# A change to a kernel

A Trainium2 kernel in raw Bass. Each change is traced through the code before it is run; then its result is given, and at the end why.

## The inputs

From the reference program:

~~~python
D_MODEL = 1024
BATCH = 1
SEQ = 128
DEPTH = 2
DEC_BATCH = 1
DEC_SEQ = 128
PAST_LEN = 128
GRID_W = 64
D_RWKV = 512
RWKV_HEAD = 64
N_RWKV_HEADS = D_RWKV // RWKV_HEAD
LORA_W = 64
LORA_A = 64
LORA_G = 128
RWKV_COLS = (D_RWKV, D_RWKV, D_RWKV, LORA_W, LORA_W, LORA_A, LORA_A, LORA_G)
D_RWKV_PROJ = 3 * D_RWKV + 2 * LORA_W + 2 * LORA_A + LORA_G
DECAY_SCALE = math.exp(-0.5)
GN_EPS = 64e-5
D_HYENA = 512
HYENA_ORDER = 2
HYENA_EMB = 33
HYENA_BANDS = (HYENA_EMB - 1) // 2
HYENA_HIDDEN = 64
HYENA_SHORT = 3
HYENA_FAST_DECAY = 0.3
HYENA_SLOW_DECAY = 1.5
HYENA_TARGET = 1e-2
D_HYENA_PROJ = (HYENA_ORDER + 1) * D_HYENA
N_BRANCH = 2
D_IN_PROJ = D_RWKV_PROJ + D_HYENA_PROJ + N_BRANCH * D_MODEL
D_FF = 2816
N_EXPERTS = 8
TOP_K = 2
D_FF_EXPERT = 1408
N_DENSE = (DEPTH + 1) // 2
N_MOE = DEPTH // 2
N_MOD = 6
DEEPNORM_ALPHA = (2 * DEPTH) ** 0.25
DEEPNORM_BETA = (8 * DEPTH) ** -0.25
LN_EPS = 1e-5
POS_BASE = 10000.0
N_KEYS = 48
~~~

The reference program's inputs, by name, type and shape:

~~~text
x_prompt: float32 [1, 128, 1024]
x_sample: float32 [1, 128, 1024]
c: float32 [1, 1024]
state_wkv: float32 [1, 2, 2, 8, 64, 64]
c_ctx: float32 [1024]
w_ada: float32 [2, 1024, 6144]
b_ada: float32 [2, 6144]
w_in: float32 [2, 1024, 5504]
rwkv_mu: float32 [2, 2, 1920]
rwkv_w0: float32 [2, 2, 512]
rwkv_w2: float32 [2, 2, 64, 512]
rwkv_a0: float32 [2, 2, 512]
rwkv_a2: float32 [2, 2, 64, 512]
rwkv_g2: float32 [2, 128, 512]
rwkv_k_k: float32 [2, 512]
rwkv_k_a: float32 [2, 512]
rwkv_r_k: float32 [2, 8, 64]
rwkv_gn_w: float32 [2, 512]
rwkv_gn_b: float32 [2, 512]
hy_conv_w: float32 [2, 3, 1536]
hy_conv_b: float32 [2, 1536]
hy_f1: float32 [2, 33, 64]
hy_fb1: float32 [2, 64]
hy_f2: float32 [2, 64, 64]
hy_fb2: float32 [2, 64]
hy_f3: float32 [2, 64, 2048]
hy_skip: float32 [2, 2, 512]
w_pa: float32 [2, 512, 1024]
w_pb: float32 [2, 512, 1024]
w_o: float32 [2, 1024, 1024]
ln_g: float32 [2, 2, 1024]
ln_b: float32 [2, 2, 1024]
ffn_w_in: float32 [1, 1024, 5632]
ffn_w_out: float32 [1, 2816, 1024]
router_w: float32 [1, 1024, 8]
router_b: float32 [1, 8]
exp_w_in: float32 [1, 8, 1024, 2816]
exp_w_out: float32 [1, 8, 1408, 1024]
~~~

## The kernel

This version passes the check below. Parts that the changes do not touch are left out, as marked.

~~~python
import math
from contextlib import ExitStack
import numpy as np
import concourse.bass as bass
from concourse import mybir
F32 = mybir.dt.float32
F32R = mybir.dt.float32r
I32 = mybir.dt.int32
U8 = mybir.dt.uint8
ALU = mybir.AluOpType
ACT = mybir.ActivationFunctionType
AX = mybir.AxisListType
# ... lines 13 to 15 left out
T = 128
G = 2
TOK = G * T
LAYERS = 2
DR = 512
NH, HD = 8, 64
RB = 15
HB = 12
GB = 16
D_IN = (RB + HB + GB) * P
DECAY_SCALE = math.exp(-0.5)
GN_EPS = 64e-5
LN_EPS = 1e-5
ALPHA = (2 * LAYERS) ** 0.25
D_FF = 2816
FF_E = 1408
NE = 8
WIDE = 3
SMALL = NE - WIDE
ORDER = [0, 1, 3, 4, 5, 6, 7, 2]
CHUNKS = [512, 512, 384]
EMB, HID = 33, 64
RING = 3
ADA = 6 * D // 256
ADA_HEAD = 2 * D // 256
EARLY = ADA_HEAD - 2
ADA_GROUPS = [(0, 0, ADA_HEAD), (0, ADA_HEAD, ADA), (1, 0, ADA_HEAD), (1, ADA_HEAD, ADA)]
TILE = 2048
LEVELS = 7
FIRST_LEVEL, REFINE = 4, 4 + LEVELS
NREF = 2
OUTPUT = REFINE + 1 + 2 * NREF
STEPS = OUTPUT + 2
# ... lines 49 to 54 stand in the diff
ROW_AT, NROW = {}, 0
for _name, _n in ROWS:
    ROW_AT[_name] = NROW
    NROW += _n
def shape_constants():
    i = np.arange(P)
    s, t = i[:, None], i[None, :]
    j = np.arange(T + 1)[None, :]
    tri = np.stack([(s < j) * 1.0 - (s < T // 2), (s >= j) * 1.0 - (s >= T // 2)], 1)
    ang = 2 * np.pi * (s * t % 256) / 256
    nyq = (-1.0) ** i
    cos_a, sin_a = np.cos(ang), np.sin(ang)
    cos_b, sin_b = cos_a.copy(), -sin_a
    cos_b[:, 0] = nyq
    sin_b = sin_b.copy()
    sin_b[:, 0] = nyq
    inv_c, inv_s = 2 * cos_a / 256, -2 * sin_a / 256
    inv_c[0, :] = 1 / 256
    inv_s[0, :] = nyq / 256
    dft = np.stack([cos_a, cos_b, sin_a, sin_b, inv_c, inv_s], 1)
    masks = np.zeros((P, 2, 4, P))
    for d, (strict, incl) in enumerate((((s < t), (s <= t)), ((s > t), (s >= t)))):
        for m, w in enumerate((strict, incl, strict, incl)):
            masks[:, d, m] = w
    level = np.zeros((P, 2, LEVELS, P))
    for lv in range(LEVELS):
        h = 1 << lv
        same = s // (2 * h) == t // (2 * h)
        level[:, 0, lv] = same & ((s // h) % 2 == 0) & ((t // h) % 2 == 1)
        level[:, 1, lv] = same & ((s // h) % 2 == 1) & ((t // h) % 2 == 0)
    lin = np.linspace(0.0, 1.0, T, dtype=np.float32)
    f = np.linspace(1e-4, 15, 16, dtype=np.float32)
    a = np.float32(2 * math.pi / T) * np.arange(T, dtype=np.float32)[:, None] * f
# ... lines 88 to 95 left out
    head = (s // HD == t // HD) * 1.0
    f4 = lambda x: np.ascontiguousarray(x, dtype=np.float32)
    return {"c_ident": f4(np.eye(P)), "c_tri": f4(tri), "c_dft": f4(dft), "c_masks": masks.astype(np.uint8), "c_level": level.astype(np.uint8),
            "c_feats": f4(feats.T), "c_window": f4(np.stack([window, window_b], 1)), "c_pos": f4(pos),
            "c_head": f4(np.stack([head, head / HD], 1)),
            "c_rank": f4(np.broadcast_to(NE - np.arange(NE), (P, NE))),
            "c_moe": f4(np.concatenate([s < t, np.broadcast_to(t + 1.0, (P, P)), np.broadcast_to(np.arange(NE), (P, NE)),
                                        np.ones((P, NE))], 1))}
def group_of(l, j):
    return next(g for g, (m, first, end) in enumerate(ADA_GROUPS) if m == l and first <= j < end)
def group_tiles(g):
    l, first, end = ADA_GROUPS[g]
    return [(l, j) for j in range(first, end)]
def wide(e):
    return e < WIDE
def place(e):
    return ORDER.index(e)
def schedule():
    sched = [("cond",)]
    for j in range(ADA_HEAD):
        sched.append(("ada", 0, j))
        sched += {0: [("bias",)], EARLY - 1: [("consts",), ("params", 0), ("first_turn",), ("row", 0, 0)],
                  EARLY: [("row", 0, 1)]}.get(j, [])
    sched += [("line", 0), ("turn", 0), ("col", 0), ("barrier",)]
    def norm(l, w, turned):
        items = [("gates", l, w), ("resid", l, w, 0), ("z", l, w, 0), ("resid", l, w, 1), ("z", l, w, 1)]
        if turned:
            items += [("ht", *turned, 0), ("ht", *turned, 1), ("ht_done", *turned)]
        return items + [("affine", l, w)]
    sched += [("ht", 0, 0, 0), ("ht", 0, 0, 1), ("ht_done", 0, 0)]
    for l in range(LAYERS):
        sched += [("in", l, i) for i in range(3)] + [("sine", l, 0), ("in", l, 3), ("sine", l, 1), ("in", l, 4), ("keys", l)]
        sched += [("in", l, 5), ("key_norms", l), ("in", l, 6), ("kk_scale", l)]
# ... lines 129 to 139 stand in the diff
            for m, j in [behind.pop(0) for _ in range(gaps[i - 8])]:
# ... lines 141 to 152 stand in the diff
            for b in range(8):
                if clock - b * HALF not in CLOCK_OF:
                    continue
                sched.append(("scan", l, b, CLOCK_OF.index(clock - b * HALF)))
                slot += 1
                given += room[CLOCK_OF.index(clock - b * HALF)]
                sched += [item for due, item in pending if due <= slot]
                pending = [(due, item) for due, item in pending if due > slot]
                while given * len(fill) // slots > used:
                    piece, after = fill[used]
                    early = [item for due, item in pending if needed(piece, item)]
                    sched += early
                    pending = [entry for entry in pending if entry[1] not in early]
                    sched.append(piece)
# ... lines 167 to 175 stand in the diff
        if l % 2 == 0:
            sched += [("pair", l, i, 0) for i in range(11)] + [("down", l, 0)]
        else:
            sched += [("router", l)]
            for q, e in enumerate(ORDER):
                before = ORDER[q - 1] if q else 0
                after = ORDER[q + 1] if q + 1 < NE else 0
                if wide(e):
                    for i in range(6):
                        sched.append(("pair", l, i, e))
                        if q == 0:
                            sched.append(("prep", l, i))
                        elif i == 0 and not wide(before):
                            sched.append(("scatter", before))
                    for i in range(6):
                        sched.append(("xdown", l, i, e))
                        if i in (2, 4) and not wide(after):
                            sched.append(("gather", after, i // 2 - 1))
                    continue
                extra = {m: [] for m in range(18)}
                extra[1] += [("silu", e, 0)] + ([] if wide(before) else [("scatter", before)])
                extra[3].append(("hid", e, 0))
                extra[5].append(("silu", e, 1))
                extra[7].append(("hid", e, 1))
                extra[9] += [("silu", e, 2), ("turnh", e, 0)]
                extra[10].append(("turnh", e, 1))
                extra[11].append(("hid", e, 2))
                extra[12].append(("turnh", e, 2))
                if not wide(after):
                    extra[14].append(("gather", after, 0))
                    extra[16].append(("gather", after, 1))
                extra[17].append(("scaled", e))
                for m in range(18):
                    sched += [("stile", l, m, e)] + extra[m]
        sched += norm(l, 1, (l + 1, 0) if l + 1 < LAYERS else None)
    sched.append(("barrier",))
    tiles = []
    for what, *a in sched:
        if what in ("in", "ada") or what == "part" and a[2] == 0:
            tiles.append(("ada" if what == "ada" else "in", a[0], a[1], 0))
        elif what == "conv" and a[1] == 0:
            tiles.append(("in", a[0], 21, 0))
# ... lines 218 to 225 left out
        elif what == "xdown":
            tiles.append(("down", *a))
        elif what == "stile":
            l, m, e = a
            tiles.append((("sg", "su")[m // 2 % 2], l, m // 4 * 2 + m % 2, e) if m < 12 else ("sd", l, m - 12, e))
    return sched, tiles
# ... lines 232 to 237 left out
class Steps:
# ... lines 239 to 243 left out
    def wait_for(self, other, value):
        self.also.append((other, value))
# ... lines 246 to 251 left out
def build(nc, A, y_prompt, y_sample, new_state):
    ctx = ExitStack()
    with ctx:
# ... lines 255 to 327 left out
        LANE, LANES = 6400, 11776 + 2 * (FILL_TO - 14) * TOK
# ... lines 329 to 413 left out
        sched, tiles = schedule()
        NT = len(tiles)
        number = {t: n for n, t in enumerate(tiles)}
# ... lines 417 to 422 left out
        for t in tiles:
            split_no.append(k)
# ... lines 425 to 429 left out
        def split(n):
            return not opening(tiles[n])
        def tile_width(n):
            kind, l, i, e = tiles[n]
            if kind == "in" and i == 7:
                return (KB, P)
            if kind == "ada" or kind == "in":
                return (KB, 256)
            if kind in ("gate", "up"):
                return (KB, 256 if l % 2 == 0 or i < 5 else P)
            if kind in ("pa", "pb"):
                return (4, 512)
            if kind in ("sg", "su"):
                return (4, CHUNKS[i // 2])
            if kind in ("down", "sd") and l % 2 == 1 and i == 5:
                return (1, D)
            return (2, D)
        def half_view(tensor, slot, n, half):
            kind, l, i, e = tiles[n]
            k, w = tile_width(n)
            if kind in ("sg", "su"):
                return tensor[:, slot, half * 1024:half * 1024 + 1024].rearrange("p (k w) -> p k w", k=2)[:, :, 0:w]
            if kind == "sd":
# ... lines 453 to 461 left out
        def tile_source(n, expert=None):
            kind, l, i, e = tiles[n]
            k, w = tile_width(n)
            if kind == "ada":
                src = A["w_ada"][l, :, i * 256:(i + 1) * 256]
            elif kind == "in":
                b = in_blocks(i)[0]
                src = A["w_in"][l, :, b * P:b * P + w]
            elif kind in ("pa", "pb"):
                src = A["w_" + kind][l, :, i * 512:(i + 1) * 512]
            elif kind == "o":
                src = A["w_o"][l, i * 256:(i + 1) * 256, :]
            elif kind in ("gate", "up"):
                half = D_FF if l % 2 == 0 else FF_E
                c = (kind == "up") * half + i * 256
                src = (A["ffn_w_in"][l // 2] if l % 2 == 0 else A["exp_w_in"][l // 2, expert])[:, c:c + w]
            elif kind in ("sg", "su"):
                c = (kind == "su") * FF_E + i // 2 * 512
                src = A["exp_w_in"][l // 2, expert][i % 2 * 512:i % 2 * 512 + 512, c:c + w]
            else:
                src = (A["ffn_w_out"][l // 2] if l % 2 == 0 else A["exp_w_out"][l // 2, expert])[i * 256:i * 256 + k * P, :]
            if kind == "sd" and k == 1:
                return src.rearrange("p (k w) -> p k w", k=2)
            return src.rearrange("(k p) w -> p k w", p=P)
        def in_scan(kind, i):
            return kind == "in" and 8 <= i < FILL_TO
        reader = []
        for kind, l, i, e in tiles:
            ends = kind == "ada" and i + 1 == ADA_GROUPS[group_of(l, i)][2]
            reader.append({"ada": "dve" if ends else None, "in": "act" if i >= 14 else "dve", "gate": "act", "up": "dve"}.get(kind))
        read_no = [sum(r == reader[n] for r in reader[:n + 1]) for n in range(NT)]
        bank_of, last_in_bank = [None] * NT, [None] * NT
        u, held = 0, {}
        for n, (kind, l, i, e) in enumerate(tiles):
# ... lines 496 to 504 stand in the diff
                u += 1
            if reader[n]:
                held[bank_of[n]] = n
        def group_end(g):
            l, first, end = ADA_GROUPS[g]
            return number["ada", l, end - 1, 0]
        pairs = [t[1:] for t in tiles if t[0] == "gate"]
        pair_no = {t: u for u, t in enumerate(pairs)}
        def act_reads_through(l):
            return read_no[max(n for n, t in enumerate(tiles) if t[0] == "gate" and t[1] == l)]
        def dve_reads_through(l):
            return read_no[max(n for n, t in enumerate(tiles) if t[0] == "up" and t[1] == l)]
        def behind_norm(i):
            l, w = divmod(i, 2)
            return number[("o", l, 3, 0) if w == 0 else ("down", l, 10 if l % 2 == 0 else 5, 0 if l % 2 == 0 else ORDER[-1])] + 2
        def moe(n):
            return tiles[n][0] in ("sg", "su", "sd") or tiles[n][0] in ("gate", "up", "down") and tiles[n][1] % 2 == 1
        moe_first = next(n for n in range(NT) if moe(n))
        small_tiles = [n for n in range(NT) if tiles[n][0] in ("sg", "su", "sd")]
        small_no = {n: q for q, n in enumerate(small_tiles)}
        def small_tile(e, m):
            return small_tiles[18 * (e - WIDE) + m]
        def slot_before(n):
            return next(q for q in range(n - 1, -1, -1) if split(q) and split_no[q] == split_no[n] - 2)
        def slot_free(engine, n, half):
            old = slot_before(n)
            if old in small_no and half == 0:
                engine.wait_ge(ev("half_done"), small_no[old] + 1)
            else:
                engine.wait_ge(tile_done, old + 1)
        flat = lambda x: x.rearrange("p a t -> p (a t)")
        act_read = sem("act_read")
        dve_read = sem("dve_read")
        barriers, seen = {}, 0
        for at_, item in enumerate(sched):
            barriers[at_] = seen
            seen += item[0] == "barrier"
        first_of = {}
        for at_, item in enumerate(sched):
            first_of.setdefault(item, at_)
        def barrier_after(item):
            return barriers[first_of[item]] + 1
# ... lines 547 to 549 left out
        def ev(name):
            if name not in E:
                E[name] = sem(name)
            return E[name]
# ... lines 554 to 569 left out
        def _(sp):
            for q, n in enumerate(order):
                if q >= RING:
                    old = order[q - RING]
                    if split(old):
# ... lines 575 to 671 left out
        def _(pe):
            mm = pe.matmul
            def ready(n):
                if split(n):
# ... lines 676 to 679 left out
            def bank_free(n):
                old = last_in_bank[n]
                if old is not None:
                    pe.wait_ge(act_read if reader[old] == "act" else dve_read, read_no[old])
            def product(n, hi, lo, part=0, parts=1):
                kind, l, i, e = tiles[n]
# ... lines 686 to 691 left out
                for b, kb in work[len(work) * part // parts:len(work) * (part + 1) // parts]:
                    out = PS[:, bank_of[n], b * TOK:(b + 1) * TOK]
# ... lines 694 to 715 left out
            def ada(l, j):
# ... lines 717 to 723 left out
                for kb in range(KB):
                    strip = slice(32 * (kb % 4), 32 * (kb % 4) + 32)
                    last = mm(PS[strip, bank_of[n], 0:256], CONDP[:, kb, at_:at_ + 32], w[:, kb, :],
                              start=j == first and kb < 4, stop=j + 1 == end and kb >= 4, skip_group_check=True)
                last.then_inc(tile_done, 1)
            def turn(g):
# ... lines 730 to 733 left out
                for b in range(2):
                    last = mm(PS[:, bank_of[n], 256 + 32 * b:288 + 32 * b], ADAR[:, b * P:(b + 1) * P], SEL[:, :],
# ... lines 736 to 902 left out
            def gn(l, part):
# ... lines 904 to 910 left out
                    pe.wait_ge(ev("gn_dve"), 6 * l + 1)
                    pe.wait_ge(ev("gn_act"), 5 * l + 1)
                    head_rows(TMP, 1, 2).then_inc(ev("gn_ps"), 1)
                elif part == 2:
                    pe.wait_ge(ev("gn_act"), 5 * l + 4)
                    head_sums(TMP3, 0, 6).then_inc(ev("gn_ps"), 1)
                else:
                    pe.wait_ge(ev("gn_dve"), 6 * l + 4)
                    head_spread(2).then_inc(ev("gn_ps"), 1)
            def sine(l, part):
                if part == 0:
                    mm(PS[0:HID, 6, 0:T], F1[:, :], FEATS[:, :], start=True, stop=True).then_inc(ev("filter_ps"), 1)
                else:
                    pe.wait_ge(ev("sines_done"), 2 * l + 1)
                    mm(PS[0:HID, 7, 0:T], F2[:, :], HD1[:, :], start=True, stop=True).then_inc(ev("filter_ps"), 1)
            def filt(l, part):
                if part in (0, 1):
                    if part == 0:
                        pe.wait_ge(f3_in, 32 * (l + 1))
                        pe.wait_ge(ev("sines_done"), 2 * l + 2)
                    else:
                        pe.wait_ge(ev("gn_dve"), 6 * l + 6)
                    for q in range(2):
                        last = mm(PS[:, (4 if part == 0 else 2) + q, :], HD2[:, :], F3[:, 2 * part + q, :], start=True, stop=True)
                    last.then_inc(ev("filter_ps"), 1)
                else:
                    o = part - 2
                    first, third = ((4, 6), (2, 7))[o]
                    pe.wait_ge(ev("filter_dve"), 4 * l + o + 3)
                    if o == 0:
                        pe.wait_ge(ev("gn_dve"), 6 * l + 5)
                    mm(PS[:, first, :], DFT[:, 0, :], HS[:, 2 * o, :], start=True, stop=True)
                    mm(PS[:, first + 1, :], DFT[:, 1, :], HS[:, 2 * o, :], start=True, stop=True)
# ... lines 944 to 949 stand in the diff
                    if o:
                        pe.wait_ge(ev("gated"), 2 * l + g + 1)
                    own = bank_of[number["in", l, 21, 0]]
                    bank = own if o and g else 1 - own
                    if g and not o:
                        pe.wait_ge(ev("zT"), 4 * l + 1)
                    elif g:
                        pe.wait_ge(act_read, read_no[number["in", l, 21, 0]])
                    for b in range(4):
                        last = pe.transpose(PS[:, bank, b * P:(b + 1) * P], HY[:, b, g * T:(g + 1) * T], IDENT[:, :])
                    last.then_inc(ev("zT_ps"), 1)
            def conv(l, o):
                i = l * 2 + o
                if o:
                    turn_z(l, o)
                else:
                    pe.wait_ge(ev("kf"), 4 * l + 4)
                for g in range(G):
                    pe.wait_ge(ev("zT"), 2 * i + g + 1)
                    mm(PS[:, 4 + 2 * g, :], DFT[:, 0, :], ZT[:, g, :], start=True, stop=True)
                    mm(PS[:, 5 + 2 * g, :], DFT[:, 3, :], ZT[:, g, :], start=True, stop=True).then_inc(ev("zF"), 1)
                if o == 0:
                    product(number["in", l, 21, 0], HTH, HTL, 0, 2)
                for g in range(G):
                    pe.wait_ge(ev("spectrum"), 2 * i + g + 1)
                    for b in range(4):
                        out, c = PS[:, 2 + g, b * P:(b + 1) * P], slice(b * P, (b + 1) * P)
                        mm(out, PAB[:, g, 0, c], DFT[:, 4, :], start=True, stop=False)
                        mm(out, CT1[:, g, c], DFT[:, 4, :], start=False, stop=False)
                        mm(out, PAB[:, g, 1, c], DFT[:, 5, :], start=False, stop=False)
                        last = mm(out, CT2[:, g, c], DFT[:, 5, :], start=False, stop=True)
                    last.then_inc(ev("conv_ps"), 1)
                if o == 0:
                    product(number["in", l, 21, 0], HTH, HTL, 1, 2)
            def merge(l, i):
# ... lines 985 to 987 left out
                for x, (kind, hi, lo) in enumerate((("pa", YAH, YAL), ("pb", YBH, YBL))):
                    n = number[kind, l, i, 0]
# ... lines 990 to 1094 left out
            def gather(e, part):
# ... lines 1096 to 1099 left out
                elif j == 0:
                    before = ORDER[place(e) - 1]
                    pe.wait_ge(act_read, read_no[number["gate", LAYERS - 1, 5, before]])
                    pe.wait_ge(dve_read, read_no[number["up", LAYERS - 1, 5, before]])
# ... lines 1104 to 1115 left out
            def stile(l, m, e):
                n, j = small_tile(e, m), e - WIDE
                kind, _, i, _ = tiles[n]
# ... lines 1119 to 1132 left out
                for half in range(2):
# ... lines 1134 to 1136 left out
                    for x in range(2 if k > 1 else 1):
                        if kind == "sd":
# ... lines 1139 to 1143 left out
                        else:
                            kb = 4 * (i % 2) + 2 * half + x
                            first, end = kb == 0, kb == KB - 1
                            hi, lo, out = XGH[:, kb, :], XGL[:, kb, :], PS[:, (0, 2, 0)[i // 2] + (kind == "su"), 0:w]
# ... lines 1148 to 1171 left out
            for item in sched:
                what, a = item[0], item[1:]
                if what == "barrier":
                    k_bar += 1
                    pe.wait_ge(act_stage, k_bar)
                    pe.wait_ge(dve_stage, k_bar)
                elif what == "in":
                    product(number["in", a[0], a[1], 0], HTH, HTL)
                elif what == "pair":
                    l, i, e = a
                    if l % 2 == 1 and i == 0 and place(e) and not wide(ORDER[place(e) - 1]):
                        j = ORDER[place(e) - 1] - WIDE
                        pe.wait_ge(ev("turned_lo"), 3 * j + 3)
                        pe.wait_ge(ev("hidden_small"), 3 * j + 3)
                    product(number["gate", l, i, e], HTH, HTL)
                    product(number["up", l, i, e], HTH, HTL)
                elif what == "down":
                    l, e = a
                    acc[0] = acc[1] = 0
                    for i in range(11):
                        pe.wait_ge(ev("pair_lo"), pair_no[l, i, e] + 1)
                        accumulate(number["down", l, i, e], AH, AL, acc, 22)
                    pe.wait_ge(act_read, act_reads_through(l))
                    pe.wait_ge(dve_read, dve_reads_through(l))
                    gate_rows(l, 1)
                elif what == "xdown":
                    l, i, e = a
                    if i == 0:
                        acc[0] = 0 if e == ORDER[0] else acc[0]
                        acc[1] = 11 * (place(e) % 2)
                        if e == ORDER[0]:
                            pe.wait_ge(ev("route_act"), 4)
                    pe.wait_ge(ev("pair_lo"), pair_no[l, i, e] + 1)
                    accumulate(number["down", l, i, e], AH, AL, acc, 11 * WIDE)
                    if i == 5 and e == ORDER[-1]:
                        pe.wait_ge(act_read, act_reads_through(l))
# ... lines 1208 to 1215 stand in the diff
                else:
                    {"cond": cond, "bias": bias, "consts": consts, "params": params, "ada": ada, "key_norms": key_norms, "kk_scale": kk_scale, "turn": turn, "ht": ht, "wprep": wprep, "scan": scan,
                     "gn": gn, "sine": sine, "ht_done": ht_done, "filter": filt, "turn_z": turn_first, "first_turn": first_turn, "conv": conv, "merge": merge, "o": out_proj, "router": router,
                     "prep": prep, "gather": gather, "stile": stile, "turnh": turnh, "scatter": scatter}[what](*a)
        @block.scalar
        def _(act):
            steps = Steps(act, sem("act_steps"))
            fn = act.activation
            def make_hi(n):
                if n >= NT or not split(n):
                    return
                m = split_no[n]
                act.wait_ge(ring_in[ring_no[n] % RING], 16 * (ring_no[n] // RING + 1))
                for half in range(2):
                    if m >= 2:
                        slot_free(act, n, half)
                    fn(half_view(WH, m % 2, n, half), half_view(WRING, ring_no[n] % RING, n, half), ACT.Copy).then_inc(hi_ready, 2)
            def split_tile(l, i, q):
                n = number["in", l, i, 0]
                m = split_no[n]
                if q == 0:
                    act.wait_ge(ring_in[ring_no[n] % RING], 16 * (ring_no[n] // RING + 1))
                    prev = next(o for o in range(n - 1, -1, -1) if split(o) and split_no[o] == m - 2)
                    act.wait_ge(tile_done, prev + 1)
                c = slice(q * TILE // 4, (q + 1) * TILE // 4)
                fn(WH[:, m % 2, c], WRING[:, ring_no[n] % RING, c], ACT.Copy).then_inc(hi_ready, 1)
            def cond():
                act.dma_start(COND[0:8, :], A["c_ctx"].rearrange("(k p) -> k p", p=P)).then_inc(cond_in, 16)
                act.dma_start(COND[8:16, :], A["c"][0].rearrange("(k p) -> k p", p=P)).then_inc(cond_in, 16)
                act.dma_start(IDENT[:, :], A["c_ident"]).then_inc(cond_in, 16)
                act.dma_start(BROW[:, :, :], A["b_ada"].rearrange("l (b p) -> b l p", p=P)).then_inc(bias_in, 16)
                for q, name in enumerate(("ln_g", "ln_b")):
                    for w in range(2):
                        act.dma_start(LNR[(2 * q + w) * KB:(2 * q + w + 1) * KB, :, :],
                                      A[name][:, w, :].rearrange("l (b p) -> b l p", p=P)).then_inc(bias_in, 16)
                act.dma_start(X[:, 0, :], A["x_prompt"][0]).then_inc(x_in, 16)
                act.dma_start(X[:, 1, :], A["x_sample"][0]).then_inc(x_in, 16)
                act.wait_ge(ev("start_ps"), 1)
                act.wait_ge(ev("pool_set"), 1)
                fn(CONDP[:, :, 30:32], PS[:, 2, 0:16].rearrange("p (g k) -> p k g", g=G), ACT.Silu).then_inc(ev("cond_silu"), 1)
            def row(l, j):
                make_hi(number["in", l, j, 0])
            def line(g):
                n = group_end(g)
                act.wait_ge(tile_done, n + 1)
                if g:
                    act.wait_ge(ev("ada_turn"), g)
                fn(ADAR[:, :], PS[:, bank_of[n], 0:256], ACT.Copy).then_inc(ev("ada_row"), 1)
            def mod_columns(l, w):
                return 3 * w * 8, (3 * w + 1) * 8
            def ht(l, w, g):
                shift, scale = mod_columns(l, w)
                act.wait_ge(ev("xT"), (2 * l + w) * 4 + 2 * g + 1)
                t = slice(g * T, (g + 1) * T)
                for kb in range(4):
                    steps(fn(HTF[:, kb, t], PS[:, 2 + 2 * g, kb * P:(kb + 1) * P], ACT.Identity,
                             bias=MODT[:, l, shift + kb, g:g + 1], scale=MODT[:, l, scale + kb, g:g + 1]))
                steps.wait()
                fn(HTH[:, 0:4, t], HTF[:, 0:4, t], ACT.Copy).then_inc(ev("ht_hi"), 1)
                steps.wait_for(ev("ht_hi"), 2 * (2 * l + w) + g + 1)
                if l == 1 and w == 1 and g == 1:
                    fn(RWH[:, :, :], RW_[:, :, :], ACT.Copy).then_inc(ev("router_hi"), 1)
            def ht_done(l, w):
                if l + w and not moe(behind_norm(2 * l + w - 1)):
# ... lines 1280 to 1286 stand in the diff
                act.wait_ge(tile_done, n + 1)
                for x, b in enumerate(in_blocks(i)):
                    src = PS[:, bank_of[n], x * TOK:(x + 1) * TOK]
                    if b < RB:
                        last = fn(RW[:, b, :], src, ACT.Identity, scale=CEN[:, b:b + 1])
                    elif b < RB + HB:
                        c = b - RB
                        last = fn(HY[:, c, :], src, ACT.Identity, scale=PT[:, ROW_AT["cw1"] + c:ROW_AT["cw1"] + c + 1],
                                  bias=PT[:, ROW_AT["cb"] + c:ROW_AT["cb"] + c + 1])
                    else:
                        last = fn(SG[:, b - RB - HB, :], src, ACT.Sigmoid)
                if i < 14:
                    last.then_inc(ev("center"), 1)
                    steps.wait_for(ev("center"), l * 14 + i + 1)
                else:
                    last.then_inc(act_read, 1)
                    steps.wait_for(act_read, read_no[n])
            def key_norms(l):
                act.wait_ge(ev("kk_dve"), 4 * l + 2)
                fn(NRM[:, :], NRM[:, :], ACT.Sqrt).then_inc(ev("kk_root"), 1)
                steps.wait_for(ev("kk_root"), l + 1)
            def wprep(l):
                act.wait_ge(ev("wprep_dve"), 2 * l + 1)
                fn(WLOW, WLOW, ACT.Tanh).then_inc(ev("wprep_act"), 1)
                for x in range(4):
                    act.wait_ge(ev("wprep_ps"), l * 7 + x + 1)
                    fn(SGW[:, x, :], PS[:, 2 + x, :], ACT.Sigmoid).then_inc(ev("wprep_act"), 1)
                for g in range(G):
                    act.wait_ge(ev("wprep_ps"), l * 7 + 5 + g)
                    steps(fn(VT[:, g, :], PS[:, 6 + g, :], ACT.Copy))
                act.wait_ge(ev("wprep_dve"), 2 * l + 2)
                steps(fn(GLOW, GLOW, ACT.Sigmoid))
# ... lines 1319 to 1355 left out
            def gn(l, part):
# ... lines 1357 to 1390 left out
            def copy_z(l, o):
                for g in range(G):
                    act.wait_ge(ev("zT_ps"), 2 * (2 * l + o) + g + 1)
                    own = bank_of[number["in", l, 21, 0]]
                    bank = own if o and g else 1 - own
                    fn(ZT[:, g, :], PS[:, bank, :], ACT.Copy).then_inc(ev("zT"), 1)
            def conv(l, o):
                if o == 0:
                    make_hi(number["in", l, 21, 0] + 2)
                    mix(l, 21)
# ... lines 1401 to 1408 left out
            def merge(l, i):
                make_hi(number["pa", l, i, 0] + 2)
                make_hi(number["pb", l, i, 0] + 2)
# ... lines 1412 to 1414 left out
            def gates(l, w):
                if w == 0:
                    for j in range(3 if l % 2 == 0 else 2):
                        make_hi(number["o", l, j, 0] + 2)
# ... lines 1419 to 1427 left out
            def router(l):
# ... lines 1429 to 1435 left out
                make_hi(moe_first)
                make_hi(moe_first + 1)
# ... lines 1438 to 1449 left out
            def stile(l, m, e):
                make_hi(small_tile(e, m) + 2)
# ... lines 1452 to 1477 left out
            def pair(l, i, e):
                n = number["gate", l, i, e]
                make_hi(n + 2)
# ... lines 1481 to 1485 left out
                fn(SL[:, u % 2, 0:w // P, :], PS[:, bank_of[n], 0:w * 2].rearrange("p (b t) -> p b t", t=TOK), ACT.Silu)\
                    .then_inc(act_read, 1)
                make_hi(n + 3)
# ... lines 1489 to 1495 left out
            def down(l, e):
                for i in range(11):
                    if number["down", l, i, e] + 2 != behind_norm(2 * l + 1):
                        make_hi(number["down", l, i, e] + 2)
            def xdown(l, i, e):
                make_hi(number["down", l, i, e] + 2)
            k_bar = 0
            for item in sched:
                what, a = item[0], item[1:]
                if what == "barrier":
# ... lines 1506 to 1511 left out
                elif what in ("in", "later"):
# ... lines 1513 to 1515 left out
                else:
                    {"cond": cond, "row": row, "line": line, "mix": mix, "split": split_tile, "ht": ht, "ht_done": ht_done, "key_norms": key_norms, "wprep": wprep,
                     "scan": scan, "gn": gn, "sine": sine, "filter": filt, "turn_z": first_turn, "conv": conv, "merge": merge,
# ... lines 1519 to 1521 left out
        def _(dve):
# ... lines 1523 to 1526 left out
            def make_lo(n):
                if n >= NT or not split(n):
                    return
                m = split_no[n]
                for half in range(2):
                    dve.wait_ge(hi_ready, 4 * m + 2 * half + 2)
                    tt(half_view(WL, m % 2, n, half), half_view(WRING, ring_no[n] % RING, n, half),
                       half_view(WH, m % 2, n, half).bitcast(F32), ALU.subtract).then_inc(lo_ready, 2)
# ... lines 1535 to 1571 left out
            def col(g):
                n = group_end(g)
                l, first, end = ADA_GROUPS[g]
                dve.wait_ge(ev("ada_turn"), g + 1)
                if g == 0:
                    steps.wait()
                k_ = end - first
                for b in range(2):
                    bias = BADT[:, l, 2 * first:2 * end].rearrange("p (t b a) -> p b t a", b=2, a=1)[:, b].broadcast_to([P, k_, 2])
                    out = MODT[:, l, 2 * first:2 * end, :].rearrange("p (t b) c -> p b t c", b=2)[:, b]
                    turned = PS[:, bank_of[n], 256 + 32 * b:256 + 32 * b + 2 * k_].rearrange("p (t c) -> p t c", c=2)
                    last = tt(out, turned, bias, ALU.add)
                    if b == 0:
                        steps(last)
                last.then_inc(dve_read, 1)
                steps.wait_for(dve_read, read_no[n])
            def ht(l, w, g):
                shift, scale = 3 * w * KB, (3 * w + 1) * KB
                dve.wait_ge(ev("xT"), (2 * l + w) * 4 + 2 * g + 2)
                t = slice(g * T, (g + 1) * T)
                for kb in range(4, 8):
                    steps(ts(HTF[:, kb, t], PS[:, 3 + 2 * g, (kb - 4) * P:(kb - 3) * P], MODT[:, l, scale + kb, g:g + 1],
                             MODT[:, l, shift + kb, g:g + 1], ALU.mult, ALU.add))
                steps.wait()
                steps(dve.tensor_copy(HTH[:, 4:8, t], HTF[:, 4:8, t]))
                steps.wait()
                dve.wait_ge(ev("ht_hi"), 2 * (2 * l + w) + g + 1)
                tt(HTL[:, :, t], HTF[:, :, t], HTH[:, :, t].bitcast(F32), ALU.subtract).then_inc(ev("ht_lo"), 1)
                steps.wait_for(ev("ht_lo"), 2 * (2 * l + w) + g + 1)
                if l == 1 and w == 1 and g == 1:
                    dve.wait_ge(ev("router_hi"), 1)
                    tt(RWL[:, :, :], RW_[:, :, :], RWH[:, :, :].bitcast(F32), ALU.subtract).then_inc(ev("router_lo"), 1)
            def ht_done(l, w):
                if l + w and not moe(behind_norm(2 * l + w - 1)):
# ... lines 1606 to 1612 stand in the diff
                if i >= 14:
                    return
                dve.wait_ge(ev("center"), l * 14 + i + 1)
                blocks = list(enumerate(in_blocks(i)))
                for side in range(2):
                    for x, b in blocks:
                        src = PS[:, bank_of[n], x * TOK:(x + 1) * TOK].rearrange("p (g t) -> p g t", g=G)
                        dst = RW[:, b, :] if b < RB else HY[:, b - RB, :]
                        dst = dst.rearrange("p (g t) -> p g t", g=G)
                        o, s = (dst[:, :, 1:T], src[:, :, 0:T - 1]) if side == 0 else (dst[:, :, 0:T - 1], src[:, :, 1:T])
                        c = b + side * (RB + HB)
                        last = stt(o, s, PT[:, c:c + 1], o, ALU.mult, ALU.add)
                        if side == 1 and (x, b) == blocks[-1]:
                            last.then_inc(dve_read, 1)
                            steps.wait_for(dve_read, read_no[n])
                        else:
                            steps(last)
                    if side == 0:
                        steps.wait()
            def keys(l):
                steps.wait()
                for b in range(4):
                    steps(ts(KK[:, b, :], RW[:, 4 + b, :], param("kk", b), None, ALU.mult))
                steps.wait()
                tt(TMP[:, :, :], KK[:, :, :], KK[:, :, :], ALU.mult).then_inc(ev("kk_dve"), 1)
            def key_norms(l):
                dve.wait_ge(ev("kk_norm"), 2 * l + 1)
                ts(NRM[:, :], PS[:, 2, 0:TOK], 1e-24, None, ALU.max).then_inc(ev("kk_dve"), 1)
                dve.wait_ge(ev("kk_root"), l + 1)
                dve.reciprocal(NRM[:, :], NRM[:, :]).then_inc(ev("kk_dve"), 1)
                steps.wait_for(ev("kk_dve"), 4 * l + 3)
            def kk_scale(l):
# ... lines 1645 to 1739 left out
            def gn(l, part):
# ... lines 1741 to 1801 left out
            def conv(l, o):
# ... lines 1803 to 1822 left out
                if o == 0:
                    make_lo(number["in", l, 21, 0] + 2)
# ... lines 1825 to 1834 left out
            def merge(l, i):
                make_lo(number["pa", l, i, 0] + 2)
                make_lo(number["pb", l, i, 0] + 2)
                dve.wait_ge(tile_done, number["pb", l, i, 0] + 1)
                dve.wait_ge(act_read, read_no[number["in", l, 21, 0]])
# ... lines 1840 to 1850 left out
            def gates(l, w):
                if w == 0:
                    for j in range(3 if l % 2 == 0 else 2):
                        make_lo(number["o", l, j, 0] + 2)
# ... lines 1855 to 1898 left out
            def router(l):
# ... lines 1900 to 1974 left out
                make_lo(moe_first)
                make_lo(moe_first + 1)
# ... lines 1977 to 2002 left out
            def stile(l, m, e):
                make_lo(small_tile(e, m) + 2)
# ... lines 2005 to 2021 left out
            def pair(l, i, e):
                n = number["gate", l, i, e]
                make_lo(n + 2)
# ... lines 2025 to 2027 left out
                dve.wait_ge(act_read, read_no[n])
# ... lines 2029 to 2033 left out
                tt(SL[:, u % 2, 0:nb, :], SL[:, u % 2, 0:nb, :],
                   PS[:, bank_of[n + 1], 0:w * 2].rearrange("p (b t) -> p b t", t=TOK), ALU.mult).then_inc(ev("hidden"), 1)
                dve.wait_ge(ev("hidden"), u + 1)
                dve.sem_inc(dve_read, 1)
                make_lo(n + 3)
# ... lines 2039 to 2042 left out
            def down(l, e):
                for i in range(11):
                    if number["down", l, i, e] + 2 != behind_norm(2 * l + 1):
                        make_lo(number["down", l, i, e] + 2)
            def xdown(l, i, e):
                make_lo(number["down", l, i, e] + 2)
            k_bar = 0
            for item in sched:
                what, a = item[0], item[1:]
                if what == "barrier":
# ... lines 2053 to 2056 left out
                elif what in ("in", "later"):
                    mixed(*a)
                elif what == "row":
                    make_lo(number["in", a[0], a[1], 0])
                elif what in ("first_turn", "cond", "o", "turn_z", "part", "ada", "turn", "z", "line", "silu", "scatter"):
                    pass
                else:
                    {"mix": mix, "split": split_tile, "bias": bias, "consts": consts, "params": params, "col": col, "keys": keys, "key_norms": key_norms, "kk_scale": kk_scale, "gating": gating,
                     "values": values, "ht": ht, "ht_done": ht_done, "wprep": wprep, "scan": scan,
                     "gn": gn, "sine": sine, "filter": filt, "conv": conv, "merge": merge, "gates": gates,
# ... lines 2067 to 2069 left out
def kernel(**inputs):
# ... lines 2071 to 2074 left out
    for name, value in [*inputs.items(), *shape_constants().items()]:
        a = np.ascontiguousarray(value)
        arrays[f"in_{name}"] = a
        aps[name] = nc.dram_tensor(f"in_{name}", a.shape, mybir.dt.from_np(a.dtype), kind="ExternalInput").ap()
    outs = [nc.dram_tensor(f"out_{i}", shape, F32, kind="ExternalOutput").ap()
# ... lines 2080 to 2083 left out
~~~

## The check

Each version is built for the chip and then run in the instruction-level simulator with its race detector on. The run must end, and the outputs must be finite and agree with the reference within bounds. A version can fail by a data race, a semaphore race, a deadlock, NaN or inf, wrong values, a read of memory that it has not written, or a refusal by the build. The simulator fills memory that was never written with NaN and refuses most reads of bytes that still belong to an earlier tile.

## Change 1, to the kernel above

~~~diff
--- before.py
+++ after.py
@@ -49,6 +49,7 @@
 CLOCK_OF = list(range(STEPS))
 HALF = (CLOCK_OF[-1] + 1) // 2
 FILL_TO = 19
+HELD_TO = 21
 ROOM = {0: 4, 1: 2, 2: 2}
 ROWS = [("mu0", RB), ("cw0", HB), ("mu1", RB), ("cw2", HB), ("cw1", HB), ("cb", HB), ("a0", 8), ("kk", 4), ("ka", 4),
         ("rk", 4), ("gw", 4), ("gb", 4), ("sk", 8), ("w0", 8)]
@@ -129,11 +130,12 @@
         sched += [("values", l), ("in", l, 7), ("wprep", l), ("barrier",)]
         fill, pieces = [], 8
         behind = [(m, j) for g in ((1, 2), (3,))[l] for m, j in group_tiles(g)]
-        gaps = ([2] * 10 + [4], [2, 1, 2, 1, 2, 1, 2, 1, 2, 1, 1])[l]
-        for i in range(8, FILL_TO):
+        gaps = ([2] * 12 + [0], [2, 1, 2, 1, 2, 1, 2, 1, 2, 1, 1, 0, 0])[l]
+        for i in range(8, HELD_TO):
             after = {p: [] for p in range(pieces)}
-            after[7].append((1, ("mix", l, i)))
-            if i + 1 < FILL_TO:
+            if i < FILL_TO:
+                after[7].append((1, ("mix", l, i)))
+            if i + 1 < HELD_TO:
                 for q in range(4):
                     after[4 + q].append((1, ("split", l, i + 1, q)))
             fill += [(("part", l, i, p, pieces), after[p]) for p in range(pieces)]
@@ -141,12 +143,11 @@
                 g = group_of(m, j)
                 ends = [(1, ("line", g)), (4, ("turn", g)), (7, ("col", g))] if j + 1 == ADA_GROUPS[g][2] else []
                 fill.append((("ada", m, j), ends))
-        fill[-1][1].extend((2 + q, ("split", l, FILL_TO + q // 4, q % 4)) for q in range(8))
         room = [ROOM.get(step, 1) for step in range(STEPS)]
         slots, slot, used, pending, given = 8 * sum(room), 0, 0, [], 0
         def needed(piece, item):
             if piece[0] == "part":
-                return piece[3] == 0 and item[0] == "split"
+                return piece[3] == 0 and (item[0] == "split" or piece[2] == HELD_TO - 1)
             g = group_of(piece[1], piece[2])
             return item[0] in ("line", "turn", "col") and item[1] < g
         for clock in range(HALF * 9):
@@ -167,9 +168,8 @@
                     pending = sorted(pending + [(slot + delay, item) for delay, item in after], key=lambda entry: entry[0])
                     used += 1
         sched += [item for due, item in pending]
-        rest = [[("part", l, i, 0, 1), ("later", l, i)] for i in range(FILL_TO, 22)]
-        sched += [("barrier",), ("gn", l, 0), ("filter", l, 0), ("turn_z", l), ("gn", l, 1)] + rest[0]
-        sched += [("gn", l, 2), ("filter", l, 2), ("gn", l, 3), ("filter", l, 1)] + rest[1] + [("filter", l, 3)]
+        sched += [("barrier",), ("gn", l, 0), ("filter", l, 0), ("gn", l, 1), ("later", l, 19), ("gn", l, 2), ("filter", l, 2)]
+        sched += [("gn", l, 3), ("later", l, 20), ("turn_z", l), ("filter", l, 1), ("filter", l, 3)]
         sched += [("conv", l, 0), ("gating", l), ("conv", l, 1)]
         sched += [("merge", l, 0), ("merge", l, 1), ("o", l)] + norm(l, 0, (l, 1))
         sched += [("params", l + 1)] if l + 1 < LAYERS else []
@@ -496,9 +496,9 @@
             if kind == "ada":
                 bank_of[n] = 1
                 last_in_bank[n] = held.get(1) if i == ADA_GROUPS[group_of(l, i)][1] else None
-            elif in_scan(kind, i):
-                bank_of[n] = 0
-                last_in_bank[n] = held.get(0)
+            elif kind == "in" and 8 <= i < HELD_TO:
+                bank_of[n] = int(i == HELD_TO - 1)
+                last_in_bank[n] = held.get(bank_of[n])
             elif reader[n]:
                 bank_of[n] = u % 2
                 last_in_bank[n] = held.get(u % 2)
@@ -944,6 +944,7 @@
                     mm(PS[:, third, :], DFT[:, 2, :], HS[:, 2 * o + 1, :], start=True, stop=True)\
                         .then_inc(ev("filter_ps"), 1)
             def turn_first(l):
+                pe.wait_ge(act_read, read_no[number["in", l, 20, 0]])
                 turn_z(l, 0)
             def turn_z(l, o):
                 for g in range(G):
@@ -1208,8 +1209,6 @@
                         pe.wait_ge(dve_read, dve_reads_through(l))
                         gate_rows(l, 1)
                 elif what == "part":
-                    if a[1] == 20:
-                        pe.wait_ge(ev("zT"), 4 * a[0] + 2)
                     product(number["in", a[0], a[1], 0], HTH, HTL, a[2], a[3])
                 elif what in ("gates", "resid", "z", "affine", "later", "row", "line", "mix", "split", "col", "keys", "values", "silu", "hid", "scaled", "gating"):
                     pass
@@ -1280,7 +1279,7 @@
                     make_hi(behind_norm(2 * l + w - 1))
                 steps.wait()
             def mixed(l, i):
-                make_hi(number["in", l, i, 0] + 2)
+                make_hi(number["in", l, 21, 0] if i == 19 else number["in", l, i, 0] + 2)
                 mix(l, i)
             def mix(l, i):
                 n = number["in", l, i, 0]
@@ -1606,7 +1605,7 @@
                     make_lo(behind_norm(2 * l + w - 1))
                 steps.wait()
             def mixed(l, i):
-                make_lo(number["in", l, i, 0] + 2)
+                make_lo(number["in", l, 21, 0] if i == 19 else number["in", l, i, 0] + 2)
                 mix(l, i)
             def mix(l, i):
                 n = number["in", l, i, 0]
~~~

### Trace

1. The hunks, in order.
 - `HELD_TO = 21` is new. `FILL_TO` stays 19, so `LANES` is unchanged.
 - The fill covers tiles 8 to 20. Tiles 19 and 20 get splits but no "mix", and `gaps` grows to 13 entries.
 - The eight trailing splits of tiles 19 and 20 go. `needed` flushes everything pending before part 0 of tile 20.
 - After the barrier, "later" 19 and 20 stand without a "part", and "turn_z" moves behind them.
 - Bank choice: tiles 8 to 19 in bank 0, tile 20 in bank 1.
 - `turn_first` waits on `act_read` for tile 20. The `zT` wait in front of part 20 goes.
 - `mixed` on ACT and DVE prepares tile 21 when i is 19.

2. Counts. With 1024 columns, ADA is 24 and ADA_HEAD is 8. Layer 0 must place groups 1 and 2, 16 + 8 = 24 pieces; the new gaps give 2*12 + 0 = 24. Layer 1 must place group 3, 16 pieces; its gaps give 5*2 + 6*1 = 16. Index `i - 8` reaches 12, inside 13 entries. The fill has 13*8 + 24 = 128 pieces in layer 0, and `given` ends equal to `slots`, so the loop ends with all 128 used. Every piece is emitted before the barrier.

3. Splits. Tile i+1 is split after parts 4 to 7 of tile i, so tile 19 is split during 18 and tile 20 during 19. Part 0 of each flushes pending splits through `item[0] == "split"`. For tile 20, `split_tile` waits for `tile_done` of the tile two splits back, number 18, which precedes part 19 on PE. No cycle is visible. Each split adds 4 to `hi_ready` (four quarters), as `make_hi` does (two halves of 2), so the cumulative count 4*m holds.

4. Does "+ 2" still name the right tile? In layer 0 the order is 19, ada, ada, 20, 21, pa0, so 19 + 2 would be the second ada piece only; tile 21 would never be prepared. The new `number["in", l, 21, 0] if i == 19` closes this. Tile 20 + 2 is pa0 because the last gap is 0. In layer 1 the order is 19, 20, 21, so both formulas agree. Then `conv` prepares 21 + 2 = pb0. Splits thus run 20, 21, pa0, pb0 in order on both engines, and `make_lo` takes the same condition.

5. WH slots. `make_hi(21)` reuses the slot of tile 19 and waits on its `tile_done`, already posted in the scan. `make_hi(pa0)` waits on tile 20, likewise posted. The filling of `order` is left out. If it follows `tiles`, with RING = 3 the run 19, a, b, 20 makes tile 20 reuse the entry of 19, freed by the split of 19 before split 20 is scheduled, and tile 21 reuses that of a, finished before the barrier. That reading gives no ring deadlock.

6. Bank 1, tile 20 against the ada accumulation. In layer 0 the last piece of group 2 is the second piece after tile 19, right in front of tile 20. Its line, turn and col carry delays 1, 4 and 7. Could part 0 of tile 20 wait on a `dve_read` whose turn stands later on PE? That would be a cycle. `needed` returns true for every pending item when `piece[2] == HELD_TO - 1`, so line(2), turn(2), col(2) stand first, in due order. `held.get(1)` is then the ada end, and `bank_free` waits `dve_read` until col has read the turned columns. In layer 1 group 3 ends after tile 18, and the same wait applies. All DVE readers among the in tiles are 13 or below, while group 1 ends after tile 15, so `read_no` matches the order of increments.

7. Bank 0, tile 19: `held.get(0)` is tile 18, read by "mix" on ACT, and part 0 waits `act_read`. Nothing later in the scan takes bank 0, since tile 20 goes to bank 1.

8. Parity of `u`. Two fewer tiles per layer leave it unchanged. Layer 0: tiles 0 to 7 take u 0 to 7 and tile 21 takes 8, bank 0. With 22 gate and up tiles u becomes 31; layer 1's tile 21 takes 39, bank 1.

9. The held banks after the barrier. Could gn or filter overwrite bank 0 or 1 before "later"? Printed filter and sine code uses banks 2 to 7. Most bank operands of gn sit in lines left out; the printed calls end in 2 or 6. Previously `turn_z` wrote bank 1 in layer 0 and bank 0 in layer 1 right after gn 0, with no bank wait for g = 0, which speaks against gn using either. No printed line shows a clash.

10. `turn_z`, o = 0, writes `1 - own`: bank 1 in layer 0 (tile 20) and bank 0 in layer 1 (tile 19). The new `pe.wait_ge(act_read, read_no[number["in", l, 20, 0]])` covers both, because ACT increments for 19 before 20. The Trainium skill's PSUM page makes an unsynchronised PE write against an ACT read on one bank and quadrant a collision, and this semaphore, attached to the reading activation, prevents it. ACT meets "later" 20 before "turn_z", so the wait can be met.

11. The removed `zT` wait kept part 20 from overwriting transposes still being copied. Part 20 now precedes them. Tile 21 goes to `own`, after `act_read` for tile 19 (layer 0) or 20 (layer 1), so it misses the transposes' bank. Conv 0 waits `zT` 2i+1 and 2i+2 before its products, and the second `turn_z` reuses `1 - own` only after that. The wait is no longer needed.

12. SG. Tiles 19 and 20 write SG blocks 10 to 13. `LANES` leaves room for 2*(19 − 14) = 10 blocks, which suggests that the lanes cover the rest during the scan. The mix of both stays after the barrier, so that overlay is respected. One ordering weakens: `tile_done` for 19 is now met before the barrier, where it formerly implied PE's gn 1. PE's printed barrier only waits. ACT still runs its own gn 1 before "later" 19, but those lines are left out, as is the SG layout. No printed line makes a race of it.

13. The late `turn_z`: HY is complete by tile 13 and changed next in DVE's conv 0. filter 1 and filter 3 keep their relative order with gn. A hidden DVE wait on `zT` inside gn would block, but none is printed.

14. Weighing: no printed line gives a certain fault. The riskiest new access is the transposes into a bank that held an unread projection, closed by the new `act_read` wait in `turn_first`; next is tile 20 in the ada bank, closed by the flush in `needed` together with `bank_free`. The remaining risk is the unseen overlay of SG blocks 10 to 13. The forecast is a pass.

Verdict before the run: it passes the check (chance of passing: 76 in 100).

### Result

The version passed the check. It also gave the right result on a Trainium2 chip.

## Why change 1 passed

A near version deadlocked:

~~~text
DeadlockException: Deadlock detected!
simulate(): machine quiescent with 8 timeline(s) still parked — deadlock:
  Core 0: ACT waits for SP, SP waits for PE, PE waits for DVE, DVE waits for ACT.
  Core 0: ACT is stuck at I-13655 (EventSemaphore, just before kernel.py:1240): ring_in0 (Sem100) is 272 and must be >= 288. SP I-307 (DMACopy, kernel.py:582) would add 16, but SP is stuck at it; 77 more instructions would add to it.
  Core 0: SP is stuck at I-307 (DMACopy, kernel.py:582): tile_done (Sem103) is 48 and must be >= 49. PE I-3983 (Matmult, kernel.py:726) would add 1, but comes 17 instructions after I-3963, where PE is stuck; 236 more instructions would add to it.
[cut]
~~~

From that version to this one:

~~~diff
--- before.py
+++ after.py
@@ -131,5 +131,5 @@
         fill, pieces = [], 8
         behind = [(m, j) for g in ((1, 2), (3,))[l] for m, j in group_tiles(g)]
-        gaps = ([2] * 10 + [4, 0, 0], [2, 1, 2, 1, 2, 1, 2, 1, 2, 1, 1, 0, 0])[l]
+        gaps = ([2] * 12 + [0], [2, 1, 2, 1, 2, 1, 2, 1, 2, 1, 1, 0, 0])[l]
         for i in range(8, HELD_TO):
             after = {p: [] for p in range(pieces)}
@@ -148,5 +148,5 @@
         def needed(piece, item):
             if piece[0] == "part":
-                return piece[3] == 0 and item[0] == "split"
+                return piece[3] == 0 and (item[0] == "split" or piece[2] == HELD_TO - 1)
             g = group_of(piece[1], piece[2])
             return item[0] in ("line", "turn", "col") and item[1] < g
@@ -1280,5 +1280,5 @@
                 steps.wait()
             def mixed(l, i):
-                make_hi(number["in", l, i, 0] + 2)
+                make_hi(number["in", l, 21, 0] if i == 19 else number["in", l, i, 0] + 2)
                 mix(l, i)
             def mix(l, i):
@@ -1606,5 +1606,5 @@
                 steps.wait()
             def mixed(l, i):
-                make_lo(number["in", l, i, 0] + 2)
+                make_lo(number["in", l, 21, 0] if i == 19 else number["in", l, i, 0] + 2)
                 mix(l, i)
             def mix(l, i):
~~~

The easiest place to break is the three-entry weight ring (`RING = 3`). Tile 19 is now split while tile 18's parts still run: `after[4 + q].append((1, ("split", l, i + 1, q)))`. On ACT `split_tile` first waits for that tile's load.

The near version put four ada pieces after tile 18 (`[2] * 10 + [4, 0, 0]`). Counting tiles from 0, tile 18 is 46, the ada pieces 47 to 50 and tile 19 is 51. The message fits: 288 = 16·18 is ring entry 51 in slot 0. Its load needs entry 48, the second ada piece, so `tile_done` must reach 49 and it stood at 48. That ada matmul lies 17 instructions behind PE's stuck point. PE waited for DVE and DVE for ACT, likely inside the scan. Since ACT stood in the split, the cycle closed.

With `[2] * 12 + [0]` tile 19 is 49 and reuses entry 46, tile 18, whose split ACT has already done. Tile 20 (52) reuses tile 19 the same way. The kernel before the change also had four pieces there in layer 0, but it hung the splits of tiles 19 and 20 on `fill[-1]`, the last ada piece.

The rule comes from the code and the message: a split placed inside the scan is safe from this cycle when the ring entries it needs are freed earlier in the schedule. The three other changed lines serve the new order: the flush in `needed`, and tile 21 named in `mixed` on ACT and on DVE.

The trace in hindsight. Step 5 decided it in part: it traced the ring for tiles 20 and 21 under an assumed `order`, but not tile 18 to tile 19, where the near version locked, and step 2 only counted the pieces. Steps 4, 6 and 10 soundly close tile 21, the ada bank and the transposes.

Step 9 is false in "right after gn 0": the old schedule had `("filter", l, 0)` between `("gn", l, 0)` and `("turn_z", l)`. Its point about the unwaited bank still stands.

Steps 5, 9, 12 and 13 rested on left-out lines. The message's 288 and 49 agree with a ring order that follows `tiles`. The simulator pass leaves no reported race in the SG overlay or gn's banks, and the chip gave the right result.

To carry over. When a tile's split moves ahead of other pieces in a schedule, count back `RING` tiles and check that the entry it reuses is freed by work placed before the split, not by a later matmul.
